# A change to a kernel

A Trainium2 kernel in raw Bass. Each change is traced through the code before it is run; then its result is given, and at the end why.

## The inputs

From the reference program:

~~~python
D_MODEL = 1024
BATCH = 1
SEQ = 512
DEPTH = 2
CHUNK = 64
HEAD_DIM = 64
ROPE_THETA = 10000.0
EPS = 1e-6
NEG = -1e30
SWA_WINDOW = 128
SWA_CHUNKS = SWA_WINDOW // CHUNK
SWA_Q_HEADS = 8
SWA_KV_HEADS = 2
SWA_GROUP = SWA_Q_HEADS // SWA_KV_HEADS
SWA_WIDTH = SWA_Q_HEADS * HEAD_DIM
SWA_KV_WIDTH = SWA_KV_HEADS * HEAD_DIM
SSM_WIDTH = 256
SSM_GROUP_CH = 16
SSM_GROUPS = SSM_WIDTH // SSM_GROUP_CH
SSM_STATE = 64
SSM_DT_MIN = 1e-3
SSM_DT_MAX = 1e-1
FOX_HEADS = 4
FOX_WIDTH = FOX_HEADS * HEAD_DIM
FOX_BLOCK = 128
MIX_WIDTH = SWA_WIDTH + SSM_WIDTH + FOX_WIDTH
D_FF = 2816
IN_SIZES = (SWA_WIDTH, SWA_KV_WIDTH, SWA_KV_WIDTH, SSM_WIDTH, FOX_WIDTH, FOX_WIDTH, FOX_WIDTH, FOX_HEADS)
IN_WIDTH = sum(IN_SIZES)
IN_SPLITS = tuple(int(s) for s in np.cumsum(IN_SIZES)[:-1])
MIX_SPLITS = (SWA_WIDTH, SWA_WIDTH + SSM_WIDTH)
kernel_name = "hymba_swa_s5_fox_macaron_trunk"
~~~

The reference program's inputs, by name, type and shape:

~~~text
x: float32 [1, 512, 1024]
norm_gains: float32 [2, 6, 1024]
ffn1_gate: float32 [2, 1024, 2816]
ffn1_up: float32 [2, 1024, 2816]
ffn1_down: float32 [2, 2816, 1024]
w_in: float32 [2, 1024, 1796]
swa_sinks: float32 [2, 8]
ssm_lambda_re: float32 [2, 16, 64]
ssm_lambda_im: float32 [2, 16, 64]
ssm_log_dt: float32 [2, 16]
ssm_b_re: float32 [2, 16, 64, 16]
ssm_b_im: float32 [2, 16, 64, 16]
ssm_c_re: float32 [2, 16, 16, 64]
ssm_c_im: float32 [2, 16, 16, 64]
ssm_d: float32 [2, 256]
ssm_glu_w: float32 [2, 256, 256]
ssm_glu_b: float32 [2, 256]
fox_f_bias: float32 [2, 4]
mix_norm_gain: float32 [2, 1024]
w_out: float32 [2, 1024, 1024]
ffn2_gate: float32 [2, 1024, 2816]
ffn2_up: float32 [2, 1024, 2816]
ffn2_down: float32 [2, 2816, 1024]
~~~

## The kernel

This version passes the check below. Parts that the changes do not touch are left out, as marked.

~~~python
from contextlib import ExitStack
import numpy as np
import concourse.bass as bass
from concourse import mybir
F32 = mybir.dt.float32
F32R = mybir.dt.float32r
BF16 = mybir.dt.bfloat16
I32 = mybir.dt.int32
ALU = mybir.AluOpType
ACT = mybir.ActivationFunctionType
AX = mybir.AxisListType
P = 128
SEQ = 512
# ... lines 14 to 19 left out
KH = KF // 2
TOK = SEQ // P
HD = 64
SWA_HEADS, FOX_HEADS = 8, 4
SWA_PAIRS, FOX_PAIRS = SWA_HEADS // 2, FOX_HEADS // 2
# ... lines 25 to 29 left out
SCALE = HD ** -0.5
# ... lines 31 to 63 left out
STAGE_GAIN = (0, 2, 4)
# ... lines 65 to 78 left out
N_SWA = SWA_PAIRS * GROUPS_OF_CHUNKS
ITEMS = [("swa", j, None, g, None) for j in range(SWA_PAIRS) for g in range(GROUPS_OF_CHUNKS)]
ITEMS += [("fox", j, 2 * j + a, i, list(range(i + 1))) for j in range(FOX_HEADS // 2) for i in range(TOK) for a in range(2)]
N_ITEMS = len(ITEMS)
N_PAIRS = SWA_PAIRS + FOX_PAIRS
def units_of(m):
    return (m, 1) if m < TILE["fc"] else (m, 2) if m == TILE["fc"] else (m + 1, 1)
def bank_of(m):
    if m in IN_BANK0:
        return 0, IN_BANK0.index(m)
    if m in IN_BANK1:
        return 1, IN_BANK1.index(m)
    return {2: 2, 3: 3, 4: 5, 5: 6, TILE["kc0"]: 7, TILE["qc1"]: 6}[m], None
# ... lines 92 to 105 left out
def ahead(s, i):
    pi = s % 3
    half = pi == 1 and i in (2, 3)
    slot = in_slot(i) if pi == 1 else gu_slot(i, s)
    since = ((6, 3, 4, 5, 6, 7, 7) if pi == 1 else (5, 4, 6, 5, 5, 7) if pi else (2, 4, 4, 5, 6, 6) if s else (2, 4, 3, 4, 4, 3))[i]
    return (s // 3) * U_LAYER + STAGE_UNIT[pi] + i, slot, KD // 2 * (half and i == 3), KD // 2 if half and i == 2 else KD, since
def n_first(s):
    return 5 if s % 3 == 1 else 4
def last_item(pr):
    return (pr + 1) * GROUPS_OF_CHUNKS if pr < SWA_PAIRS else N_SWA + (pr - SWA_PAIRS + 1) * 2 * TOK
# ... lines 116 to 140 left out
def build(nc, x, norm_gains, ffn1_gate, ffn1_up, ffn1_down, w_in, swa_sinks, lam_re, lam_im, log_dt,
# ... lines 142 to 148 left out
    with ExitStack() as ctx:
        def sb(name, shape, dt=F32):
            return ctx.enter_context(nc.sbuf_tensor(name, shape, dt))
        def sem(name):
            return ctx.enter_context(nc.semaphore(name))
        hT = sb("hT", [P, KD, SEQ])
        with ExitStack() as alias:
            hrow = alias.enter_context(nc.sbuf_tensor("hrow", [P, KD, SEQ], F32))
# ... lines 157 to 166 left out
        sig = sb("sig", [P, 2, SEQ])
        full = sb("full", [P, 2, SEQ])
        sq = sb("sq", [P, 2, SEQ])
# ... lines 170 to 179 left out
        sinks = sb("sinks", [P, DEPTH, SWA_PAIRS])
        nsinks = sb("nsinks", [P, DEPTH, SWA_PAIRS])
# ... lines 182 to 188 left out
        rrow = sb("rrow", [P, TOK])
# ... lines 190 to 193 left out
        with ExitStack() as alias:
            alias.enter_context(nc.sbuf_tensor("par_head", [P, 8, SEQ], F32))
            par = alias.enter_context(nc.sbuf_tensor("par", [P, 2, SEQ], F32))
            maskf = alias.enter_context(nc.sbuf_tensor("maskf", [P, K_COS - K_CAUSAL], F32))
            alias.enter_context(nc.sbuf_tensor("par_rest", [P, 12 * SEQ - (K_COS - K_CAUSAL)], F32))
            xrow = alias.enter_context(nc.sbuf_tensor("xrow", [P, KD, SEQ], F32))
        with ExitStack() as setup:
            def at(name, shape):
                return setup.enter_context(nc.sbuf_tensor(name, shape, F32))
# ... lines 203 to 223 left out
        qa = sb("qa", [P, SWA_PAIRS, SEQ])
# ... lines 225 to 237 left out
        va = sb("va", [P, TOK, P])
        vc = sb("vc", [P, FOX_PAIRS, TOK, P])
        vT = sb("vT", [P, SEQ])
        cosr = sb("cosr", [P, 2, SEQ])
# ... lines 242 to 257 left out
        gelu_tiles = [(sig[:, 0, :], sig[:, 1, :]), (rot[:, 0, :], rot[:, 1, :])]
        branch_r = [hst[:, 0, :], hst[:, 1, :], gst[:, 0, :]]
        ps = [ctx.enter_context(nc.psum_tensor(f"ps{b}", [P, SEQ], F32)) for b in range(8)]
# ... lines 261 to 284 left out
        yv = sem("gained_output_ready")
# ... lines 286 to 311 left out
        dve_c = sem("vector_step")
# ... lines 313 to 348 left out
        swp = sem("swapped_halves_ready")
        qk_rdy = sem("rotated_tile_ready")
# ... lines 351 to 381 left out
        s_hcopy = sem("residual_rows_copied")
        s_row = sem("output_rows_transposed")
        s_rowc = sem("output_rows_ready")
        s_out = sem("output_stored")
# ... lines 386 to 395 left out
        def _(sp):
            x_rows = xrow[:, :, :].rearrange("p (t a) n -> p t a n", t=TOK)
            def x_quarter(i):
                sp.dma_start(x_rows[:, :, i // 2, i % 2 * 2 * P:(i % 2 + 1) * 2 * P],
                             x[0].rearrange("(t p) d -> p t d", p=P)[:, :, i * 2 * P:(i + 1) * 2 * P]).then_inc(s_in2[i], 16)
            sp.dma_start(ident[:, :], const[:, K_ID:K_ID + P]).then_inc(s_in, 16)
            x_quarter(0)
            def late_params():
                sp.dma_start(par[R_LRE:R_LRE + 16, 1, 0:P],
                             lam_re.rearrange("l (t g) s -> (l t) (g s)", g=2)).then_inc(s_par, 16)
                sp.dma_start(par[R_LIM:R_LIM + 16, 1, 0:P],
                             lam_im.rearrange("l (t g) s -> (l t) (g s)", g=2)).then_inc(s_par, 16)
                sp.dma_start(par[R_LDT:R_LDT + 16, 1, P:P + 2],
                             log_dt.rearrange("l (t g) -> (l t) g", g=2)).then_inc(s_par, 16)
                sp.dma_start(par[R_B:R_B + 16, 1, 0:P], mix_gain.rearrange("l (k p) -> (l k) p", p=P)).then_inc(s_par, 16)
                sp.dma_start(par[R_B + 16:R_C, 1, 0:P], glu_b.rearrange("l (k p) -> (l k) p", p=P)).then_inc(s_par, 16)
                sp.dma_start(maskf[:, :], const[:, K_CAUSAL:K_COS]).then_inc(s_par, 16)
            def load(n, slot, dst, src):
                sp.wait_ge(w_split, n + 1)
                sp.sem_inc(sp_gate, 1)
                sp.dma_start(dst, src).then_inc(landed[slot], 16)
            def columns(w, l, c0):
                return w[bass.ds(l, 1), :, c0].rearrange("a (k p) f -> p (a k) f", p=P)
            def ffn_loads(l, base_gu, base_down, gate, up, down):
                first = l == 0 and base_gu == U_GU1
                if first:
                    for i in range(4):
                        load(i, i, raw[:, i, 0:KD, :], columns((gate, up)[i % 2], l, slice(i // 2 * P, i // 2 * P + P)))
                        if i == 1:
                            x_quarter(1)
                    x_quarter(2)
                    x_quarter(3)
                    late_params()
                with sp.Fori(1 if first else 0, KF // 2) as j:
                    for i in range(4):
                        load(l * U_LAYER + j * 4 + base_gu + i, i, raw[:, i, 0:KD, :],
                             columns((gate, up)[i % 2], l, bass.ds(j * (2 * P) + (i // 2) * P, P)))
                with sp.Fori(0, KD // 2) as j:
                    for i in range(4):
                        rows = slice((i % 2) * KH * P, (i % 2 + 1) * KH * P)
                        load(l * U_LAYER + j * 4 + base_down + i, i, raw[:, i, :, :],
                             down[bass.ds(l, 1), rows, bass.ds(j * (2 * P) + (i // 2) * P, P)]
                             .rearrange("a (k p) f -> p (a k) f", p=P))
            def mixer_params(l):
                sp.wait_ge(y_used, l * (3 * KD) + KD + 2)
                sp.dma_start(view2(cosr[:, :, :]), const[:, K_COS:K_ALL]).then_inc(m_load, 16)
                sp.dma_start(gluw[:, :, :], glu_w[bass.ds(l, 1)].rearrange("a (k p) n -> p (a k) n", p=P)).then_inc(m_load, 16)
            for l in range(DEPTH):
                ffn_loads(l, U_GU1, U_DOWN1, ffn1_gate, ffn1_up, ffn1_down)
                for m, (_, c0) in enumerate(COLS):
                    u0, nu = units_of(m)
                    nk = KD // nu
                    if u0 == 7:
                        mixer_params(l)
                    for h in range(nu):
                        u = u0 + h
                        load(l * U_LAYER + U_IN + u, u % 4, raw[:, u % 4, 0:nk, :],
                             w_in[bass.ds(l, 1), h * nk * P:(h + 1) * nk * P, c0:c0 + P]
                             .rearrange("a (k p) f -> p (a k) f", p=P))
                with sp.Fori(0, N_OUT // 4) as j:
                    for i in range(4):
# ... lines 457 to 467 stand in the diff
            pe.wait_ge(dve_c, 1)
            for _ in range(SPIN_START):
                pe.matmul(ps[0][:, 0:P], ones[:, :], ones[:, :], start=True, stop=True, skip_group_check=True)
            def turn_x(k):
                if k % 2 == 0:
                    pe.wait_ge(s_in2[k // 2], 16)
                if k >= 4:
                    pe.wait_ge(h_new, k - 3)
                for t in range(TOK):
                    mm = pe.transpose(ps[4 + k % 4][:, t * P:(t + 1) * P],
                                      xrow[:, 2 * t + k // 4, (k % 4) * P:(k % 4 + 1) * P], ident[:, :])
                mm.then_inc(s_xt, 1)
            def turn_params():
                pe.wait_ge(s_set, 1)
                pe.wait_ge(h_new, 7)
                pe.transpose(ps[PARAM_BANK][:, 0:R_C], par[0:R_C, 1, 0:P], ident[0:R_C, 0:R_C]).then_inc(s_set2, 1)
            pe.wait_ge(s_in, 16 * 2)
            pe.transpose(ps[3][:, 0:96], par[0:96, 0, 0:P], ident[0:96, 0:96]).then_inc(s_set2, 1)
            for _ in range(SPIN_X[0]):
                pe.matmul(ps[2][:, 0:P], ones[:, :], ones[:, :], start=True, stop=True, skip_group_check=True)
            for k in range(2):
                turn_x(k)
            for _ in range(SPIN_X[1]):
                pe.matmul(ps[2][:, 0:P], ones[:, :], ones[:, :], start=True, stop=True, skip_group_check=True)
            def three(bank, slot, kw, kx, first, last):
                pe.matmul(bank, w_tile(True, slot, kw), xh[:, kx, :], start=first, stop=False)
                pe.matmul(bank, w_tile(True, slot, kw), xl[:, kx, :], start=False, stop=False)
                return pe.matmul(bank, w_tile(False, slot, kw), xh[:, kx, :], start=False, stop=last)
            def unit_x(n, slot, bank, k0=0, nk=KD, between=None):
                pe.wait_ge(w_split, n + RAW_SLOTS + 1)
                for k in range(nk):
                    if k == 3 and between is not None:
                        between()
                    mm = three(bank, slot, k, k0 + k, k0 + k == 0, k0 + k == KD - 1)
                mm.then_inc(unit_done, 1)
            def first_four(cols, xn, s):
                seen = set()
                order = FIRST if s else FIRST0
                if s:
                    for cols_h in (FIRST_HALF, SECOND_HALF):
                        first = cols_h is FIRST_HALF
                        for k in range(HALVED):
# ... lines 510 to 513 left out
                            for u in ALL4:
                                if u not in seen:
                                    seen.add(u)
# ... lines 517 to 531 left out
                for step, (ks, us_) in enumerate(order):
# ... lines 533 to 537 left out
                    for u in us_:
                        if u not in seen:
                            seen.add(u)
# ... lines 541 to 566 left out
            def post_sum_first(s):
                pe.wait_ge(sq_h0, s + 1)
                pe.matmul(ps[POST_BANK][:, FIRST_HALF], ones[:, :], sq[:, 1, FIRST_HALF], start=False, stop=True,
                          skip_group_check=True).then_inc(post_h0, 1)
            def post_sum_second(s):
                pe.wait_ge(sq_rdy, s * KD + KD)
                pe.matmul(ps[POST_BANK][:, SECOND_HALF], ones[:, :], sq[:, 1, SECOND_HALF], start=False, stop=True,
# ... lines 574 to 665 left out
                        if halves and i >= 2:
                            down_halves(i, slot)
                            continue
                        bank = ps[DOWN[i // 2]][:, :]
                        for k in range(KH):
                            f = (i % 2) * KH + k
                            pe.matmul(bank, wh[:, slot, k, :], Hh[:, f, :], start=(f == 0), stop=False)
                            pe.matmul(bank, wh[:, slot, k, :], Hl[:, f, :], start=False, stop=False)
                            mm = pe.matmul(bank, wl[:, slot, k, :], Hh[:, f, :], start=False, stop=(f == KF - 1))
                        mm.then_inc(unit_done, 1)
                last = l == DEPTH - 1 and f_ffn == 1
                down_pair(0, True)
                if last:
                    residual_rows((0, 1))
                    down_pair(1, False)
                    residual_rows((2, 3))
                with pe.Fori(2 if last else 1, KD // 2 if last else KD // 2 - 1) as j:
                    down_pair(j, False)
                if last:
                    output_rows(l * (3 * KD) + d_base)
                else:
                    down_pair(KD // 2 - 1, False, True)
            def residual_rows(ts):
                pe.wait_ge(h_new, DEPTH * 3 * KD)
                pe.wait_ge(gu_free, DEPTH * 2 * KF + 2)
                for t in ts:
                    if t >= 2:
                        pe.wait_ge(s_hcopy, 2 * t - 2)
                    for half in range(2):
                        for k in range(4):
                            mm = pe.transpose(ps[2 * (t % 2) + half][:, k * P:(k + 1) * P],
                                              hT[:, 4 * half + k, t * P:(t + 1) * P], ident[:, :])
                        mm.then_inc(s_hrow, 1)
            def output_rows(dn):
                def turn_y(t, half):
                    for k in range(4):
# ... lines 702 to 711 stand in the diff
                              start=(t == 0), stop=False, skip_group_check=True)
                pe.wait_ge(sq_rdy, dn + KD)
                for t in range(TOK):
# ... lines 715 to 722 stand in the diff
                turn_y(3, 1)
            def mixer(l):
                base = l * U_LAYER + U_IN
                def bank_free(m):
                    b, place = bank_of(m)
                    if place is not None:
                        pe.wait_ge(proj_free[b], l * len((IN_BANK0, IN_BANK1)[b]) + place + 1)
                def project(m, between=None):
                    b, place = bank_of(m)
                    bank_free(m)
                    u0, nu = units_of(m)
                    for h in range(nu):
                        unit_x(base + u0 + h, in_slot(u0 + h), ps[b][:, :], h * (KD // nu), KD // nu, between)
                def project_part(m, q0, q1):
                    b, place = bank_of(m)
                    u = units_of(m)[0]
                    if q0 == 0:
                        bank_free(m)
                        if m == TILE["kc0"]:
                            pe.wait_ge(y0_rdy, l * 2 + 2)
                        if m == TILE["qc1"]:
                            pe.wait_ge(v_rdy, l * 3 + 2)
                        pe.wait_ge(w_split, base + u + RAW_SLOTS + 1)
                    for k in range(q0 * (KD // 4), q1 * (KD // 4)):
                        mm = three(ps[b][:, :], in_slot(u), k, k, k == 0, k == KD - 1)
                    if q1 == 4:
                        mm.then_inc(unit_done, 1)
                def values(v):
                    pe.wait_ge(vt_rdy, l * 3 + v + 1)
                    for t in range(TOK):
                        mm = pe.transpose(ps[VT_BANK[v]][:, t * P:(t + 1) * P], vT[:, t * P:(t + 1) * P], ident[:, :])
                    mm.then_inc(vt_mm, 1)
                def shifted_values():
                    pe.wait_ge(f_x, l + 1)
                    for t in range(TOK - 1):
                        mm = pe.transpose(ps[VS_BANK][:, t * P:(t + 1) * P], vT[:, CHUNK + t * P:CHUNK + (t + 1) * P], ident[:, :])
                    mm.then_inc(vs_mm, 1)
                def ssm_in():
                    pe.wait_ge(mat_ld, (l + 1) * 16)
                    pe.wait_ge(u_ld, (l + 1) * (16 * CL))
                    pe.wait_ge(qk_rdy, l * (1 + SWA_PAIRS) + 2)
# ... lines 764 to 791 left out
                def scores(n):
# ... lines 793 to 797 left out
                    if kind == "swa":
                        if n == 0:
                            pe.wait_ge(vs_rdy, l + 1)
                        if i == 0:
                            pe.wait_ge(qk_rdy, l * (1 + SWA_PAIRS) + 2 + j)
# ... lines 803 to 830 left out
                def attend(n):
                    kind, j, h, i, keys = ITEMS[n]
                    pe.wait_ge(pt_rdy, l * N_ITEMS + n + (1 if kind == "swa" else 2))
                    pr = j if kind == "swa" else SWA_PAIRS + j
# ... lines 835 to 840 left out
                    if i == 0 and pr >= 2:
                        pe.wait_ge(o_free, l * N_PAIRS + (pr if pr >= SWA_PAIRS else pr - 1))
# ... lines 843 to 866 left out
                def fox_sum(d):
                    pe.wait_ge(b_sq, l * KD + d + 1)
                    pe.matmul(ps[BRANCH[2][0]][:, :], ones[:, :], sq[:, d % 2, :], start=(d == 6), stop=(d == 7)).then_inc(b_mm, 1)
                def glu():
                    pe.wait_ge(y_ld, (l + 1) * 16)
                    pe.wait_ge(o_free, l * N_PAIRS + SWA_PAIRS - 1)
# ... lines 873 to 963 left out
        def _(act):
            act.dma_start(par[0:96, 0, 0:P], norm_gains.rearrange("l g (k p) -> (l g k) p", p=P)).then_inc(s_in, 16)
            act.wait_ge(dve_c, 2)
# ... lines 967 to 973 left out
            def ssm_functions():
# ... lines 975 to 978 left out
                act.activation(ssm[:, 9, :], ssm[:, 7, :], ACT.Sin, scale=0.5).then_inc(s_act0, 1)
# ... lines 980 to 990 left out
            def root(total, width, r, lns, ln_count, done):
                act.activation(r, total, ACT.Ln, bias=eps_t[:, :], scale=1.0 / width).then_inc(lns, 1)
                act.wait_ge(lns, ln_count)
                act.activation(r, r, ACT.Exp, scale=-0.5).then_inc(done, 1)
            def x_half(s, d, cols_h, ready, count, done):
                l, pi = s // 3, s % 3
                act.wait_ge(ready, count)
                act.activation(xh[:, d, cols_h], hT[:, d, cols_h], ACT.Copy,
                               scale=prm[:, bass.ds(l * 48 + STAGE_GAIN[pi] * KD + d, 1)]).then_inc(done, 1)
            def square_half(s, last_unit, which):
# ... lines 1001 to 1006 left out
                act.activation(sq[:, 1, cols_h], ps[b][:, cols_h], ACT.Square).then_inc(sq_rdy if which else sq_h0, 1)
            def post_norm(s):
                if s + 1 == 3 * DEPTH:
                    act.wait_ge(post_sum, s + 1)
                    root(ps[POST_BANK][:, 0:TOK], D_MODEL, rrow[:, :], ln_rdy, s * 2 + 2, post_r)
# ... lines 1012 to 1021 left out
            def square_in(s, d):
# ... lines 1023 to 1026 left out
                act.activation(sq[:, d % 2, :], hT[:, d, :], ACT.Square).then_inc(psq, 1)
            def pre_norm(s):
# ... lines 1029 to 1031 left out
                for d in range(HALVED, KD if s else 0):
                    act.wait_ge(h_new, s * KD + d + 1)
                    act.activation(xh[:, d, :], hT[:, d, :], ACT.Copy,
                                   scale=prm[:, bass.ds(l * 48 + STAGE_GAIN[pi] * KD + d, 1)]).then_inc(x_hi, 1)
# ... lines 1036 to 1053 left out
            def square_out(dn, last_unit, bank):
                act.wait_ge(unit_done, last_unit + SPLIT_SLOTS + 1)
                act.wait_ge(y_used, dn + 1)
                act.activation(sq[:, bank % 2, :], ps[bank][:, :], ACT.Square).then_inc(sq_rdy, 1)
            def ssm_matrix(l, step):
                act.wait_ge(z_mm, l * STEPS + step + 1)
                bank = ps[SET_BANK[step % 2]]
                if step == 0:
                    for h in range(2):
                        r = slice(64 * h, 64 * h + 64)
                        act.activation(cblk[r, :, :, 1 - h, :].rearrange("p r t c -> p (r t) c"),
                                       ident[r, 0:16].unsqueeze(1).to_broadcast([64, 2 * ST, 16]), ACT.Copy,
                                       scale=0.0).then_inc(act_c, 1)
                        for ri in range(2):
                            src = bank[r, ri * 2 * P:(ri + 1) * 2 * P].rearrange("p (t g c) -> p t g c", g=2, c=16)
                            act.activation(cblk[r, ri, :, h, :], src[:, :, h, :], ACT.Copy,
                                           scale=-1.0 if ri else 1.0).then_inc(act_c, 1)
                    for ri in range(2):
                        for h in range(2):
                            r = slice(64 * h, 64 * h + 64)
                            src = bank[r, ri * 2 * P:(ri + 1) * 2 * P].rearrange("p (t g c) -> p t g c", g=2, c=16)
                            last = act.activation(cT[r, ri, :, :], src[:, :, h, :], ACT.Copy, scale=-1.0 if ri else 1.0)
# ... lines 1076 to 1086 left out
            def residual_rows(t):
                for half in range(2):
                    act.wait_ge(s_hrow, 2 * t + half + 1)
                    act.activation(hrow[:, 2 * t + half, :], ps[2 * (t % 2) + half][:, :], ACT.Copy).then_inc(s_hcopy, 1)
            def ffn(l, base_gu, base_down, f_ffn, d_base):
                def silu(fn):
                    act.wait_ge(si_v, fn * 2 + 1)
                    act.activation(sig[:, 1, :], sig[:, 0, :], ACT.Silu).then_inc(si_a, 1)
# ... lines 1095 to 1121 left out
                    return {u + 3 - 4 * j: step for u, step in STEP_UNIT.items()} if f_ffn == 0 else {}
                four(2, steps(2), 2)
                if f_ffn == 0:
                    for j in range(3, SET_J):
                        four(j, steps(j), 0, l + 1 if j == SET_J - 1 else None)
                with act.Fori(3 if f_ffn else SET_J, KF // 2) as j:
                    four(j, {})
                fn = tiles + KF - 1
                def down_pair(j, peeled, rows=()):
                    for i in range(4):
                        n = j * 4 + (l * U_LAYER + base_down + i)
                        split(n, j + (l * U_LAYER + base_down) // 4, i, down_slot(i), KH)
                        if i == 1:
                            for t in rows:
                                residual_rows(t)
                        if peeled and i == 0:
                            silu(fn)
                            function_set(EXP_LN_SET)
                            high(fn, 1, bass.ds(KF - 1, 1))
                        if i % 2 == 1 and not (peeled and i == 1):
                            square_out(j * 2 + (l * (3 * KD) + d_base + i // 2 - 1), n - 2, DOWN[1 - i // 2])
                last = l == DEPTH - 1 and f_ffn == 1
                down_pair(0, True)
                if last:
                    down_pair(1, False, (0, 1))
                    down_pair(2, False, (2, 3))
                with act.Fori(3 if last else 1, KD // 2) as j:
                    down_pair(j, False)
                s = l * 3 + 2 * f_ffn
                if s + 1 < 3 * DEPTH:
                    for i in range(n_first(s + 1)):
                        split_ahead(s + 1, i)
                    square_half(s, l * U_LAYER + base_down + N_DOWN - 1, 0)
                else:
                    square_out(l * (3 * KD) + d_base + KD - 1, l * U_LAYER + base_down + N_DOWN - 1, DOWN[1])
            def mixer(l):
# ... lines 1158 to 1168 stand in the diff
                    dst = va[:, :, :] if v == 0 else vc[:, v - 1, :, :]
                    act.activation(view2(dst), ps[VT_BANK[v]][:, :], ACT.Copy).then_inc(v_rdy, 1)
                    if v == 0:
                        act.wait_ge(vs_mm, l + 1)
                        act.activation(kz[:, 2, 0:(TOK - 1) * P], ps[VS_BANK][:, 0:(TOK - 1) * P], ACT.Copy).then_inc(vs_rdy, 1)
                def forget():
                    r = slice(CUM0, P)
                    act.wait_ge(f_x, l + 1)
                    act.activation(full[r, 0, :], full[r, 1, :], ACT.Abs, bias=fbias[r, bass.ds(l, 1)]).then_inc(f_e, 1)
                    act.wait_ge(f_e, l * 2 + 1)
                    act.activation(full[r, 0, :], full[r, 0, :], ACT.Exp, scale=-1.0).then_inc(f_e, 1)
                    act.wait_ge(f_e, l * 2 + 2)
                    act.activation(full[r, 0, :], full[r, 0, :], ACT.Ln, bias=ones[r, 0:1]).then_inc(f_ln, 1)
                rotated = 0
                for u in range(5, N_AHEAD + 3):
                    if u > 6:
                        split_unit(base + u, in_slot(u))
                    m = u - 3
                    if m > TILE["fc"] and COLS[m][0][:2] in ("ka", "qa"):
                        swap(m, rotated)
                        rotated += 1
                    if m == TILE["fc"] + 2:
                        forget()
                    if m == TILE["va"] + 3:
                        values(0)
                def exps(n):
                    kind, j, h, i, keys = ITEMS[n]
                    act.wait_ge(s_max, l * N_ITEMS + n + 1)
                    b = n % PROBS
                    if kind == "swa":
                        for cc, _ in chunks_of(i):
                            act.activation(prob[:, b, cc * P:(cc + 1) * P], ps[S_BANK[n % 2]][:, cc * P:(cc + 1) * P], ACT.Exp,
                                           bias=stat[:, b, cc:cc + 1], accum_out=stat[:, b, 4 + cc:5 + cc]).then_inc(act_c, 1)
                        act.activation(stat[:, b, 8:12], stat[:, b, 0:4], ACT.Exp, bias=sinks[:, l, j:j + 1]).then_inc(s_exp, 1)
                    else:
                        nk = len(keys) * P
# ... lines 1205 to 1214 left out
                def pair_out(pr):
                    act.wait_ge(pv_mm, l * N_ITEMS + last_item(pr))
                    dst = qa[:, pr, :] if pr < SWA_PAIRS else qf[:, 2 * (pr - SWA_PAIRS), :]
                    act.activation(dst, ps[PV_OF[pr]][:, :], ACT.Copy).then_inc(o_free, 1)
                def square(d):
# ... lines 1220 to 1230 left out
                    act.activation(sq[:, d % 2, :], src, ACT.Square).then_inc(b_sq, 1)
                def sigmoid_of(z, c, done):
                    act.activation(z, z, ACT.Exp, scale=-c).then_inc(gl_a, 1)
# ... lines 1234 to 1236 left out
                    act.activation(z, z, ACT.Exp, scale=-1.0).then_inc(gl_a, 1)
                def gate_step(m, step):
                    z, done = gst[:, m, :], l * 12 + 6
                    if step == 0:
                        act.wait_ge(gl_lg, l * 2 + m + 1)
                        act.activation(z, z, ACT.Exp, scale=-1.0).then_inc(gl_a, 1)
# ... lines 1243 to 1245 left out
                    else:
                        act.wait_ge(gl_a, done + (2, 5)[m])
                        act.activation(z, z, ACT.Exp, scale=-1.0).then_inc(gl_a, 1)
# ... lines 1249 to 1310 left out
            def x_start(k):
                act.wait_ge(s_xt, k + 1)
                act.activation(xh[:, k, :], ps[4 + k % 4][:, :], ACT.Copy, scale=prm[:, k:k + 1]).then_inc(x_hi, 1)
# ... lines 1314 to 1339 left out
        def _(dve):
            V = nc.vector
            steps = [0]
            def link(ins):
                steps[0] += 1
                ins.then_inc(dve_c, 1)
                dve.wait_ge(dve_c, steps[0])
# ... lines 1347 to 1351 left out
            V.memset(ones[:, :], 1.0).then_inc(dve_c, 1)
            V.memset(eps_t[:, :], EPS).then_inc(dve_c, 1)
# ... lines 1354 to 1376 left out
            def ssm_angles():
# ... lines 1378 to 1386 left out
                for c in (C1, C2, C3):
                    link(V.scalar_tensor_tensor(s(TH), s(T1), -c, s(TH), ALU.mult, ALU.add))
# ... lines 1389 to 1391 left out
            def ssm_inverse():
                tt(T1, LR, LR, ALU.mult)
                tt(T2, LI, LI, ALU.mult)
                tt(DEN, T1, T2, ALU.add)
# ... lines 1396 to 1418 left out
            def pre_sum(s, d0=0, d1=KD):
                for d in range(d0, d1):
                    dve.wait_ge(psq, s * KD + d + 1)
                    if d == 1:
                        V.tensor_tensor(acc[:, :], sq[:, 0, :], sq[:, 1, :], ALU.add).then_inc(sq_sum, 1)
                    elif d:
                        dve.wait_ge(sq_sum, s * (KD - 1) + d - 1)
                        V.tensor_tensor(acc[:, :], acc[:, :], sq[:, d % 2, :], ALU.add).then_inc(sq_sum, 1)
            def out_last(l, dn, y, d, half, bank, which):
                dve.wait_ge(sq_rdy, dn + 1)
                V.tensor_scalar(y, ps[bank][:, :], prm[:, bass.ds(l * 48 + which * KD + d, 1)], half,
                                ALU.mult, ALU.mult).then_inc(yv, 1)
                dve.wait_ge(yv, dn + 1)
                dve.sem_inc(y_used, 1)
            def out_tile(l, dn, y, d, half, bank, which, first):
                dve.wait_ge(sq_rdy, dn + 1)
                V.tensor_scalar(y, ps[bank][:, :], prm[:, bass.ds(l * 48 + which * KD + d, 1)], half,
                                ALU.mult, ALU.mult).then_inc(yv, 1)
                if first:
                    V.tensor_copy(acc[:, :], sq[:, bank % 2, :]).then_inc(y_used, 1)
                else:
                    dve.wait_ge(y_used, dn + 2)
                    V.tensor_tensor(acc[:, :], acc[:, :], sq[:, bank % 2, :], ALU.add).then_inc(y_used, 1)
            def out_half(s, y, half, gain, which):
# ... lines 1443 to 1447 left out
                V.tensor_scalar(y(KD - 1, cols_h), ps[b][:, cols_h], prm[:, bass.ds(s // 3 * 48 + gain * KD + KD - 1, 1)], half,
                                ALU.mult, ALU.mult).then_inc(yv if which else yv_h0, 1)
            def post_norm(s, y, half, gain):
                def norm_half0(d):
                    V.tensor_tensor(y(d, FIRST_HALF), y(d, FIRST_HALF), rstd[:, FIRST_HALF], ALU.mult).then_inc(yn_h0, 1)
                    dve.wait_ge(yn_h0, s * HALVED + d + 1)
                    V.tensor_tensor(hT[:, d, FIRST_HALF], hT[:, d, FIRST_HALF], y(d, FIRST_HALF), ALU.add).then_inc(h_new0, 1)
                def norm(d):
# ... lines 1456 to 1458 left out
                    V.tensor_tensor(hT[:, d, cols_h], hT[:, d, cols_h], y(d, cols_h), ALU.add).then_inc(h_new, 1)
# ... lines 1460 to 1465 left out
                dve.wait_ge(yv, s * KD + KD - 1)
# ... lines 1467 to 1472 left out
                out_half(s, y, half, gain, 1)
                dve.wait_ge(yv, s * KD + KD)
# ... lines 1475 to 1483 left out
            def ffn(l, base_gu, base_down, f_ffn, d_base, post_gain):
                def silu(fn, b, between, late=None):
                    V.tensor_tensor(sig[:, 0, :], ps[2 * b][:, :], rstd[:, :], ALU.mult).then_inc(si_v, 1)
                    between()
                    dve.wait_ge(si_a, fn + 1)
                    V.tensor_tensor(sig[:, 1, :], sig[:, 1, :], rstd[:, :], ALU.mult).then_inc(si_v, 1)
                    if late is not None:
                        late()
                def times_up(fn, fb, b, n_up):
                    dve.wait_ge(unit_done, n_up + SPLIT_SLOTS + 1)
                    dve.wait_ge(si_v, fn * 2 + 2)
                    V.tensor_tensor(full[:, fb, :], ps[2 * b + 1][:, :], sig[:, 1, :], ALU.mult).then_inc(h_full, 1)
# ... lines 1496 to 1523 left out
                def powers_step(k):
# ... lines 1525 to 1534 left out
                    step = (lambda: V.tensor_tensor(a, c_i, p_i, ALU.mult), lambda: V.tensor_tensor(b, c_i, p_r, ALU.mult),
                            lambda: V.tensor_tensor(o_r, c_r, p_r, ALU.mult), lambda: V.tensor_tensor(o_i, c_r, p_i, ALU.mult),
                            lambda: V.tensor_tensor(o_r, o_r, a, ALU.subtract if k < 6 else ALU.add),
                            lambda: V.tensor_tensor(o_i, o_i, b, ALU.add) if k < 6 else V.tensor_tensor(o_i, b, o_i, ALU.subtract))
# ... lines 1539 to 1566 left out
                fn = tiles + KF - 1
                def down_pair(j, peeled):
                    for i in range(4):
                        n = j * 4 + (l * U_LAYER + base_down + i)
                        low(n, i, down_slot(i), KH)
                        if peeled and i == 0:
                            dve.wait_ge(unit_done, l * U_LAYER + base_gu + N_GU - 2 + SPLIT_SLOTS + 1)
                            silu(fn, gu_pair(KF - 1), lambda: low_h(fn - 1, 0, bass.ds(KF - 2, 1)))
                            times_up(fn, 1, gu_pair(KF - 1), l * U_LAYER + base_gu + N_GU - 1)
                            low_h(fn, 1, bass.ds(KF - 1, 1))
                        if i % 2 == 1 and not (peeled and i == 1):
                            d = j * 2 + (i // 2 - 1)
                            out_tile(l, d + (l * (3 * KD) + d_base),
                                     yF[:, bass.ds(d, 1), :].rearrange("p a n -> p (a n)"), d, 0.5,
                                     DOWN[1 - i // 2], post_gain, peeled)
                down_pair(0, True)
                with dve.Fori(1, KD // 2) as j:
                    down_pair(j, False)
                s = l * 3 + 2 * f_ffn
                if s + 1 < 3 * DEPTH:
                    for i in range(n_first(s + 1)):
                        low_ahead(s + 1, i)
                    out_half(s, lambda d, c: yF[:, d, c], 0.5, post_gain, 0)
                else:
                    out_last(l, l * (3 * KD) + d_base + KD - 1, yF[:, KD - 1, :], KD - 1, 0.5, DOWN[1], post_gain)
            def mixer(l):
                base = l * U_LAYER + U_IN
                mlink = link
                def complete(m):
                    u0, nu = units_of(m)
                    dve.wait_ge(unit_done, base + u0 + nu - 1 + SPLIT_SLOTS + 1)
                def free(m, done=None, count=0):
                    if bank_of(m)[1] is not None:
                        if done is not None:
                            dve.wait_ge(done, count)
                        dve.sem_inc(proj_free[bank_of(m)[0]], 1)
                def rotate(m, r, scale, outs):
                    dve.wait_ge(swp, l * (1 + SWA_PAIRS) + r + 1)
# ... lines 1605 to 1616 stand in the diff
                                    ps[bank_of(m)[0]][:, :].rearrange("p (c j) -> p c j", j=CL),
                                    rstd[:, :].rearrange("p (c j) -> p c j", j=CL), ALU.mult).then_inc(us_rdy, 1)
                    free(m, us_rdy, l * 2 + m + 1)
                def value_columns(m, v):
                    complete(m)
                    if v:
                        dve.wait_ge(vt_mm, l * 3 + v)
                        dve.wait_ge(vs_mm, l + 1)
                    V.tensor_tensor(vT[:, :], ps[bank_of(m)[0]][:, :], rstd[:, :], ALU.mult).then_inc(vt_rdy, 1)
                    free(m, vt_rdy, l * 3 + v + 1)
                def fox_tile(m, order):
                    complete(m)
                    name = COLS[m][0]
                    dst, scale = (qf, SCALE) if name[0] == "q" else (kf, 1.0)
                    if name == "kc0":
                        dve.wait_ge(o_mm, l + 1)
                        dve.wait_ge(sy_mm, l + 1)
                    for a in range(2):
                        rows = slice(HD * a, HD * a + HD)
                        V.scalar_tensor_tensor(dst[0:HD, 2 * int(name[2]) + a, :], ps[bank_of(m)[0]][rows, :], scale,
                                               rstd[rows, :], ALU.mult, ALU.mult).then_inc(fox_rdy if a else dve_c, 1)
                    steps[0] += 1
                    free(m, fox_rdy, l * 4 + order + 1)
                def forget(m):
                    r = slice(CUM0, P)
                    complete(m)
                    mlink(V.tensor_tensor(full[r, 1, :], ps[bank_of(m)[0]][r, :], rstd[r, :], ALU.mult))
                    free(m)
                    dve.sem_inc(f_x, 1)
                def forget_sum():
                    r = slice(CUM0, P)
                    dve.wait_ge(f_ln, l + 1)
                    mlink(V.tensor_scalar(full[r, 1, :], full[r, 1, :], fbias[r, bass.ds(l, 1)], 0.0,
                                          ALU.add, ALU.min))
                    mlink(V.tensor_tensor(full[r, 1, :], full[r, 1, :], full[r, 0, :], ALU.subtract))
                    mlink(V.tensor_tensor_scan(full[r, 0, :], ones[r, 0:1].to_broadcast([32, SEQ]), full[r, 1, :], 0.0,
                                               ALU.mult, ALU.add))
                    mlink(V.tensor_scalar(full[r, 1, :], full[r, 0, :], -1.0, None, ALU.mult))
                    dve.sem_inc(cum_rdy, 1)
                def ssm_turn():
# ... lines 1657 to 1662 left out
                    V.tensor_tensor(rot[:, 0, :], rot[:, 0, :], rot[:, 1, :], ALU.add).then_inc(rot_rdy, 1)
                    V.tensor_tensor(rot[:, 2, :], rot[:, 2, :], rot[:, 3, :], ALU.subtract).then_inc(rot_rdy, 1)
                def ssm_scan():
                    dve.wait_ge(rot_rdy, l * 6 + 6)
                    for ri in range(2):
                        V.tensor_tensor_scan(gst[:, ri, :], dec[:, :, :].rearrange("p t c -> p (t c)"),
                                             rot[:, 2 * ri, :], 0.0, ALU.mult, ALU.add).then_inc(sc_rdy, 1)
                def maxes(n):
# ... lines 1671 to 1673 left out
                    if kind == "swa":
                        mlink(V.tensor_reduce(stat[:, b, 0:4], ps[S_BANK[n % 2]][:, :].rearrange("p (c k) -> p c k", k=P),
# ... lines 1676 to 1681 left out
                def norms(n):
# ... lines 1683 to 1685 left out
                    if kind == "swa":
                        mlink(V.tensor_tensor(stat[:, b, 4:8], stat[:, b, 4:8], stat[:, b, 8:12], ALU.add))
                        mlink(V.reciprocal(stat[:, b, 4:8], stat[:, b, 4:8]))
# ... lines 1689 to 1691 left out
                    else:
                        nk = len(keys) * P
                        mlink(V.reciprocal(stat[:, b, 2:3], stat[:, b, 2:3]))
# ... lines 1695 to 1715 left out
                for i in range(2):
                    mlink(V.tensor_tensor(cosr[:, i, :], cosr[:, i, :], rstd[:, :], ALU.mult))
# ... lines 1718 to 1742 left out
                for s_ in range(N_ITEMS + LAG_N):
# ... lines 1744 to 1756 left out
                    if s_ in GELU_AT:
# ... lines 1758 to 1760 left out
                        mlink(V.tensor_tensor(a2, y, y, ALU.mult))
                        mlink(V.tensor_scalar(a2, a2, 0.044715, 1.0, ALU.mult, ALU.add))
                        mlink(V.tensor_tensor(z, a2, y, ALU.mult))
# ... lines 1764 to 1769 left out
                    if s_ == GLU_AT + 1:
                        dve.wait_ge(gl_mm, l * 2 + 2)
                        for m in range(2):
                            V.tensor_scalar(gst[:, m, :], ps[GLU_BANK[m]][:, :],
                                            prm[:, bass.ds(R_GLUB + l * 2 + m, 1)], -40.0,
                                            ALU.add, ALU.max).then_inc(gl_lg, 1)
# ... lines 1776 to 1781 left out
                    if s_ in ADD_AT:
                        d = ADD_AT[s_]
                        dve.wait_ge(b_sq, l * KD + d + 1)
                        if d in (1, 5):
                            if d == 5:
                                dve.wait_ge(b_mm, l * 4 + 1)
                            V.tensor_tensor(acc[:, :], sq[:, 0, :], sq[:, 1, :], ALU.add).then_inc(b_add, 1)
                        else:
                            dve.wait_ge(b_add, l * 4 + d - 1)
                            V.tensor_tensor(acc[:, :], acc[:, :], sq[:, d % 2, :], ALU.add).then_inc(b_add, 1)
# ... lines 1792 to 1819 left out
            low_ahead(0, 0)
            low_ahead(0, 1)
            x_keep(0)
            x_rest(2)
            x_rest(3)
            x_keep(1)
            low_ahead(0, 2)
            x_keep(2)
            low_ahead(0, 3)
            x_keep(3)
            x_rest(4)
            x_keep(4)
            pre_sum(0, 0, 2)
            x_rest(5)
            x_keep(5)
            spread()
            pre_sum(0, 2, 3)
            x_rest(6)
            x_keep(6)
            pre_sum(0, 3, 4)
            x_rest(7)
            x_keep(7)
            pre_sum(0, 4, KD)
            low_ahead(0, 4)
            ssm_columns()
            ssm_angles()
            low_ahead(0, 5)
            for l in range(DEPTH):
                ffn(l, U_GU1, U_DOWN1, 0, 0, 1)
                post_norm(l * 3, lambda d, c: yF[:, d, c], 0.5, 1)
                mixer(l)
                post_norm(l * 3 + 1, lambda d, c: yM[:, d, c], 1.0, 3)
                ffn(l, U_GU2, U_DOWN2, 1, 2 * KD, 5)
                if l < DEPTH - 1:
                    post_norm(l * 3 + 2, lambda d, c: yF[:, d, c], 0.5, 5)
# ... lines 1855 to 1861 stand in the diff
        def _(pool):
            G = nc.gpsimd
            def await_(semaphore, value):
                pool.wait_ge(semaphore, value)
                pool.sem_inc(pool_gate, 1)
            (LR, LI, LDT, DT, MAG, TH, KK, RR, SN, SH, CS, ABR, ABI, T1, T2, DEN, ZR, ZI) = range(18)
            pool.memset(fbias[:, :], 0.0).then_inc(pool_c, 1)
            pool.wait_ge(pool_c, 1)
            await_(s_in2[3], 16)
            pool.dma_start(fbias[P - FOX_HEADS:P, :], fox_f_bias.rearrange("l h -> h l"),
                           allow_slow_non_contiguous=True).then_inc(s_small, 16)
            pool.dma_start(sinkr[:, :, :].rearrange("p l h -> p (l h)"),
                           swa_sinks.rearrange("l h -> (l h)").unsqueeze(0).to_broadcast([P, DEPTH * SWA_HEADS]))\
                .then_inc(s_small, 16)
            n = [1]
            def settle(ins):
                n[0] += 1
                ins.then_inc(pool_c, 1)
                await_(pool_c, n[0])
            def times(o, x, y, a, b):
                (o_r, o_i), (x_r, x_i), (y_r, y_i) = o, x, y
                G.tensor_tensor(a, x_i, y_i, ALU.mult)
                G.tensor_tensor(b, x_i, y_r, ALU.mult)
                G.tensor_tensor(o_r, x_r, y_r, ALU.mult)
                settle(G.tensor_tensor(o_i, x_r, y_i, ALU.mult))
                G.tensor_tensor(o_r, o_r, a, ALU.subtract)
                settle(G.tensor_tensor(o_i, o_i, b, ALU.add))
            def square_wk():
                G.tensor_tensor(wk[:, 2:4, :], wk[:, 0:2, :], wk[:, 0:2, :], ALU.mult)
                settle(G.tensor_tensor(wk[:, 4, :], wk[:, 0, :], wk[:, 1, :], ALU.mult))
                G.tensor_tensor(wk[:, 0, :], wk[:, 2, :], wk[:, 3, :], ALU.subtract)
                settle(G.tensor_tensor(wk[:, 1, :], wk[:, 4, :], wk[:, 4, :], ALU.add))
            def wk_wide(w):
                return [wk[:, i, :].unsqueeze(2).to_broadcast([P, ST, w]) for i in range(2)]
            def pair(t, sl):
                return [t[:, ri, :, sl] for ri in range(2)]
            def scratch(w):
                return [ptmp[:, i, 0:ST * w].rearrange("p (t w) -> p t w", w=w) for i in range(2)]
            def ssm_products():
# ... lines 1901 to 1907 left out
                settle(G.tensor_scalar(s(CS), s(T1), -2.0, 1.0, ALU.mult, ALU.add))
                tt(ABR, MAG, CS, ALU.mult)
                tt(ABI, MAG, SN, ALU.mult)
                settle(G.tensor_scalar(s(ABR), s(ABR), -1.0, None, ALU.add))
                tt(T1, ABR, LR, ALU.mult)
                tt(T2, ABI, LI, ALU.mult)
                tt(T1, T1, T2, ALU.add)
# ... lines 1915 to 1919 left out
            def ssm_setup(l):
# ... lines 1921 to 1980 left out
                settle(G.tensor_tensor(resp[r, :, :], resp[r, :, :], dtmp[r, :, :], ALU.add))
# ... lines 1982 to 1994 left out
            for l in range(DEPTH):
# ... lines 1996 to 2017 left out
                settle(G.tensor_tensor(hst[:, 1, :], hst[:, 1, :], im_c, ALU.add))
# ... lines 2019 to 2078 left out
~~~

## The check

Each version is built for the chip and then run in the instruction-level simulator with its race detector on. The run must end, and the outputs must be finite and agree with the reference within bounds. A version can fail by a data race, a semaphore race, a deadlock, NaN or inf, wrong values, a read of memory that it has not written, or a refusal by the build. The simulator fills memory that was never written with NaN and refuses most reads of bytes that still belong to an earlier tile.

## Change 1, to the kernel above

~~~diff
--- before.py
+++ after.py
@@ -457,11 +457,15 @@
                         load(l * U_LAYER + j * 4 + U_OUT + i, i, raw[:, i, 0:KD, :],
                              columns(w_out, l, bass.ds(j * (4 * P) + i * P, P)))
                 ffn_loads(l, U_GU2, U_DOWN2, ffn2_gate, ffn2_up, ffn2_down)
-            for t in range(TOK):
+            for t in range(TOK - 1):
                 sp.wait_ge(s_rowc, 2 * t + 2)
                 sp.dma_start(out[0, t * P:(t + 1) * P, :],
                              hrow[:, 2 * t:2 * t + 2, :].rearrange("p a n -> p (a n)")).then_inc(s_out, 16)
-            sp.wait_ge(s_out, 16 * TOK)
+            for half in range(2):
+                sp.wait_ge(s_rowc, 2 * TOK - 1 + half)
+                sp.dma_start(out[0, (TOK - 1) * P:TOK * P, half * SEQ:(half + 1) * SEQ],
+                             hrow[:, 2 * TOK - 2 + half, :]).then_inc(s_out, 16)
+            sp.wait_ge(s_out, 16 * (TOK + 1))
         @block.tensor
         def _(pe):
             pe.sem_inc(unit_done, SPLIT_SLOTS)
@@ -702,10 +706,6 @@
                         mm = pe.transpose(ps[ROW_BANK[t][half]][:, k * P:(k + 1) * P],
                                           yF[:, 4 * half + k, t * P:(t + 1) * P], ident[:, :])
                     mm.then_inc(s_row, 1)
-                pe.wait_ge(s_hcopy, 2 * TOK)
-                pe.wait_ge(yv, dn + 4)
-                for t in range(3):
-                    turn_y(t, 0)
                 pe.wait_ge(y_used, dn + KD + 1)
                 for t in range(TOK):
                     pe.matmul(ps[POST_BANK][:, t:t + 1], acc[:, t * P:(t + 1) * P], ones[:, 0:1],
@@ -715,8 +715,13 @@
                     mm = pe.matmul(ps[POST_BANK][:, t:t + 1], sq[:, 1, t * P:(t + 1) * P], ones[:, 0:1],
                                    start=False, stop=True, skip_group_check=True)
                 mm.then_inc(post_sum, 1)
+                pe.wait_ge(s_hcopy, 2 * TOK)
+                pe.wait_ge(yv, dn + 4)
+                turn_y(0, 0)
                 pe.wait_ge(y_used, dn + KD + 2)
-                for t in range(3):
+                turn_y(0, 1)
+                for t in range(1, 3):
+                    turn_y(t, 0)
                     turn_y(t, 1)
                 turn_y(3, 0)
                 pe.wait_ge(post_r, 3 * DEPTH)
@@ -1158,11 +1163,11 @@
                 base = l * U_LAYER + U_IN
                 def swap(m, r):
                     act.wait_ge(unit_done, base + units_of(m)[0] + SPLIT_SLOTS + 1)
-                    if r:
-                        act.wait_ge(qk_rdy, l * (1 + SWA_PAIRS) + r)
+                    if r > 1:
+                        act.wait_ge(qk_rdy, l * (1 + SWA_PAIRS) + r - 1)
                     for q in range(4):
                         o = 32 * (q ^ 1)
-                        act.activation(sig[o:o + 32, 1, :], ps[bank_of(m)[0]][32 * q:32 * q + 32, :],
+                        act.activation((sig, sq)[r % 2][o:o + 32, 1, :], ps[bank_of(m)[0]][32 * q:32 * q + 32, :],
                                        ACT.Copy).then_inc(swp if q == 3 else act_c, 1)
                 def values(v):
                     act.wait_ge(vt_mm, l * 3 + v + 1)
@@ -1605,12 +1610,13 @@
                     mlink(V.scalar_tensor_tensor(sig[:, 0, :], ps[bank_of(m)[0]][:, :], scale, cosr[:, 0, :],
                                                  ALU.mult, ALU.mult))
                     free(m)
-                    mlink(V.scalar_tensor_tensor(sig[:, 1, :], sig[:, 1, :], scale, cosr[:, 1, :], ALU.mult, ALU.mult))
+                    other = (sig, sq)[r % 2]
+                    mlink(V.scalar_tensor_tensor(other[:, 1, :], other[:, 1, :], scale, cosr[:, 1, :], ALU.mult, ALU.mult))
                     for dst, rows in outs[:-1]:
-                        V.tensor_tensor(dst, sig[rows, 0, :], sig[rows, 1, :], ALU.add).then_inc(dve_c, 1)
+                        V.tensor_tensor(dst, sig[rows, 0, :], other[rows, 1, :], ALU.add).then_inc(dve_c, 1)
                         steps[0] += 1
                     dst, rows = outs[-1]
-                    V.tensor_tensor(dst, sig[rows, 0, :], sig[rows, 1, :], ALU.add).then_inc(qk_rdy, 1)
+                    V.tensor_tensor(dst, sig[rows, 0, :], other[rows, 1, :], ALU.add).then_inc(qk_rdy, 1)
                 def ssm_input(m):
                     complete(m)
                     V.tensor_tensor(us[:, m, :].rearrange("p (j c) -> p c j", j=CL),
@@ -1855,7 +1861,7 @@
             dve.wait_ge(post_r, 3 * DEPTH)
             for t in range(TOK):
                 for half in range(2):
-                    dve.wait_ge(s_row, half * 3 + t + 1 if t < 3 else 7 + half)
+                    dve.wait_ge(s_row, 2 * t + half + 1)
                     V.scalar_tensor_tensor(hrow[:, 2 * t + half, :], ps[ROW_BANK[t][half]][:, :], rrow[:, t:t + 1],
                                            hrow[:, 2 * t + half, :], ALU.mult, ALU.add).then_inc(s_rowc, 1)
         @block.gpsimd
~~~

### Trace

1. The diff, in order.
 - sp tail: the last 128-row store becomes two half-row stores, using `s_rowc`, `s_out` and `hrow[:, 6:8]`.
 - PE `output_rows`: the first `turn_y(t, 0)` group and its waits on `s_hcopy` and `yv` move below the `POST_BANK` sums. The order becomes (0,0), (0,1), (1,0), (1,1), (2,0), (2,1), (3,0), (3,1).
 - ACT `swap`: odd r writes `sq[:, 1, :]` in place of `sig[:, 1, :]`, and the `qk_rdy` wait is one lower and starts at r = 2.
 - DVE `rotate`: reads the same alternating buffer through `other`.
 - DVE tail: the `s_row` wait becomes `2 * t + half + 1`.

2. Stores. The loop runs t = 0, 1, 2 with waits of 2, 4, 6. The halves then wait for 7 and 8. DVE increments `s_rowc` once per (t, half), eight times, and the seventh is (3,0), which writes `hrow[:, 6, :]`. The source `hrow[:, 2 * TOK - 2 + half, :]` is index 6 or 7, shape [128, 512]. The destination is rows 384 to 512, columns 0:512 or 512:1024, also [128, 512]. The first half leaves while DVE writes index 7, which is different bytes.

3. Could the shared `s_out` be met too early? Increments are 3 + 2 = 5 stores of 16, total 80, and the only printed wait is `16 * (TOK + 1)` = 80. The Trainium skill's DMA page warns that two transfers in flight on one semaphore make intermediate values ambiguous; here only the complete total is awaited.

4. `s_row` numbering. PE increments at the end of each `turn_y`: (0,0)=1, (0,1)=2, (1,0)=3, (1,1)=4, (2,0)=5, (2,1)=6, (3,0)=7, (3,1)=8. DVE waits at t=0 for 1, 2; at t=1 for 3, 4; at t=2 for 5, 6; at t=3 for 7, 8. The pairs match.

5. Which protection did the moved waits give the `POST_BANK` matmuls? `pe.wait_ge(s_hcopy, 2 * TOK)` used to stand before them. Residual transposes use banks `2 * (t % 2) + half`, so 0 to 3, and ACT reads those in `hrow` copies. The value of `POST_BANK` is left out; suppose it is among 0 to 3.
 The remaining wait is `y_used >= dn + KD + 1`. `square_out` waits `dn + 1` for a two-deep `sq`, and `out_tile` waits `dn + 2` before its own increment, so the count carries an offset of 2. The value therefore means that tiles d = 0..6 are added.
 Tile 6 needs ACT's square in `down_pair` j=3, i=3. The copies for rows 2, 3 are in `down_pair(2, False, (2, 3))` at i=1, earlier on ACT, whose queue the PSUM page gives as strict FIFO. ACT copies, then ACT square, then DVE add, then PE: the order is carried by `sq_rdy` and `y_used`.

6. Does moving `turn_y(t, 0)` past the sums harm a bank? In the old order (0,0), (1,0), (2,0) were written before the `start=(t == 0)` matmuls and read by DVE only after `post_r`. Had one of them been `POST_BANK`, the sums would have overwritten its columns. So these three banks differ from `POST_BANK`, and ACT's root read of `POST_BANK` cannot collide with their new position. (0,1), (1,1), (2,1) and (3,0) already stood between `post_sum` and the `post_r` wait. (3,1) still follows `post_r`.

7. Operands of the moved transposes. (0,0) reads `yF[:, 0:4, ...]` after `yv >= dn + 4`. (0,1) reads tiles 4..7 after `y_used >= dn + KD + 2`, which `out_last` adds only after `dve.wait_ge(yv, dn + 1)`, with its own dn at base + 7. (1,0) and (2,0) come later. DVE's read of `hrow` still follows `s_hcopy`, because `s_row` = 1 comes after that wait on PE.

8. Cycle check. ACT's root needs `post_sum`, which needs `y_used` +KD+1 and `sq_rdy` dn+KD. Neither needs a turned row. `out_last` needs only `sq_rdy`. DVE then waits for `post_r` before reading rows, and PE waits for no `s_rowc` in the printed part. No cycle.

9. `swap` and `rotate`, reuse. There are 1 + 4 = 5 rotations per layer. `qk_rdy` increments once per rotation.
 - r=0: `sig`, no wait, as before.
 - r=1: `sq`, no wait.
 - r=2: `sig`, waits 5l+1, so rotation 0 has read it.
 - r=3: `sq`, waits 5l+2, rotation 1 done.
 - r=4: `sig`, waits 5l+3, rotation 2 done.
 `dve.wait_ge(swp, l * (1 + SWA_PAIRS) + r + 1)` still orders each read after its four copies. Both sides use `(sig, sq)[r % 2]`, and `rotated` counts up from 0 with each swap. All four quarters cover partitions 0 to 127, so no unwritten bytes are read.

10. Does swap 1 overwrite `sq[:, 1, :]` still in use? Its last earlier contents are the pre-norm square of d=7, read by DVE `pre_sum` at d=7. The sum then goes through `acc` and the norm to ACT's root for `rstd`. ACT's pre-norm precedes its mixer in each stage, though its closing lines are left out. The `sq` readers of the preceding post-norm lie earlier again.

11. Who overwrites `sq[:, 1, :]` after rotation 3? `square(d)` for odd d does so on ACT. The old swap 4 waited for rotation 3; the new one does not. The printed exps wait for `s_max`, which DVE raises in `maxes`, in its item loop. The rotate calls are in left-out lines; scores of pair 2 wait for `qk_rdy` 5l+4, and odd squares depend on attended pairs. Nothing printed places a square ahead of rotation 3, but this is the least visible edge.

12. Bank use with ACT one tile further ahead. Swap r+1 waits for that tile's `unit_done`. If both tiles share bank 0 or 1, PE waited for `proj_free`, raised after DVE's `mlink` read. Otherwise the banks differ. DVE reads bank r only after `swp`. No collision.

13. Legality. `sq` is F32 SBUF, with quarters starting at 0/32/64/96. In the adds `sig[rows, 0, :]` and `other[rows, 1, :]` have the same start partition, so the VectorE page's quadrant hazard does not arise. No new allocation.

14. Weighing. The semaphore numbers agree, and the moved waits are replaced by a chain through ACT order. The riskiest new access is swap 1 and 3 writing `sq[:, 1, :]`; the reuse is closed by `act.wait_ge(qk_rdy, l * (1 + SWA_PAIRS) + r - 1)`, with the edges at both ends partly in unprinted lines. The forecast is a pass; the alternative would be a data race on `sq`.

Verdict before the run: it passes the check (chance of passing: 86 in 100).

### Result

The version failed with a data race.

~~~text
RaceCondition: Single-core race (core 0)
WRITE(sig) without proper synchronization with prior op READ(sig) which is DVE instruction #280, but this WRITE is only synchronized with DVE instructions through #278.
Prior Instruction I-11083 : DVE TensorTensor out=[dt.float32@kz_set+131072:[[2048, 64], [1, 512]]] in=[dt.float32@sig_set:[[1024, 64], [1, 512]], dt.float32@sig_set+512:[[1024, 64], [1, 512]]] op=AluOpType.add  update:S[vector_step]++1
Current Instruction I-11091 : DVE TensorScalarPtr wait:S[swapped_halves_ready]>=2 out=[dt.float32@sig_set:[[1024, 128], [1, 512]]] in=[dt.float32@ps6_set:[[512, 128], [1, 512]], 0.125, dt.float32@cosr_set:[[1024, 128], [1, 512]]] op0=AluOpType.mult reverse0=False op1=AluOpType.mult reverse1=False apply_transpose=False is_tensor_scalar_addr=False is_scalar_tensor_tensor=True is_tensor_tensor_scan=False negate_second_output=False  update:S[vector_step]++1
~~~

## Trying a fix

The message names rotation 1 of layer 0: I-11091 waits for `swapped_halves_ready` >= 2 and writes `sig[:, 0, :]`. The unsynchronized reader is I-11083, DVE #280, a rotation 0 add into `kz`; the writer is synchronized through #278 only. The adds are not linked, so `rotate` relied on `swap` r waiting for `qk_rdy` 5l + r before raising `swp`. The change lowered that to 5l + r - 1, and swap 1 waits for none. But only the second half alternates between `sig` and `sq`; every rotation still writes `sig[:, 0, :]`. While plane 0 stays single, a repair must put each such write after the previous rotation's last add. A DVE wait for `qk_rdy` 5l + r does that for r = 1 to 4 and leaves ACT one swap ahead; restoring the ACT wait would undo the change.

~~~diff
--- before.py
+++ after.py
@@ -1608,4 +1608,6 @@
                 def rotate(m, r, scale, outs):
                     dve.wait_ge(swp, l * (1 + SWA_PAIRS) + r + 1)
+                    if r:
+                        dve.wait_ge(qk_rdy, l * (1 + SWA_PAIRS) + r)
                     mlink(V.scalar_tensor_tensor(sig[:, 0, :], ps[bank_of(m)[0]][:, :], scale, cosr[:, 0, :],
                                                  ALU.mult, ALU.mult))
~~~

The awaited increment belongs to the last add of rotation r - 1, earlier in the same queue, so no cycle arises and the count is reachable. No space is added. The remaining risk is a fault the first one hid, chiefly the later reuse of `sq[:, 1, :]` or the changed output tail; both look ordered, so a pass is likely. Chance of passing: 88 in 100.

The patched version passed the check.

The patched version passed the whole check, so the new wait closes the reported race and no second fault showed; it was not run on a chip. The patch cures the fault. It keeps the alternating plane 1, the lowered ACT wait and the new output tail, and gives up only starting a rotation's first multiply before the previous rotation's last add is complete.

## Why change 1 failed

The message supplies the rule: same-engine order on DVE does not settle this write after read. An add followed only by `steps[0] += 1` adds no wait, and an `mlink` waits after its own instruction, too late for its own write. Before the change the order ran from DVE through ACT and back by `swp`. The Trainium skill's VectorE page measures stale same-engine reads after writes; this fault is a write after a read, and neither version was run on a chip, so harm on a chip is unclear.

The trace in hindsight. Step 9 is where it went wrong. It listed r=1 as "`sq`, no wait" and asked only whether the alternating plane 1 was free. It never asked what else the removed `qk_rdy` wait protected. Following `qk_rdy` to `swp` to `rotate` for r = 1, and listing what `rotate` writes first, would have shown it. Step 12 considered ACT running a tile further ahead, but looked only at the PSUM banks.

Step 14's fallback, a data race on `sq`, had the right class but the wrong buffer; the trace gave it as a small chance. The edge that step 11 called least visible is not in the message, and the patched version passes with it as it was. Recounted, the `s_row`, `s_out`, `y_used` and plane 1 `qk_rdy` numbers hold.

To carry over. When a buffer is doubled and a wait on another engine is relaxed for it, list every buffer that the old wait protected through the chain, including planes that stay single and are reused by the same engine.
